# A change to a kernel

A Trainium2 kernel in raw Bass. Each change is traced through the code before it is run; then its result is given, and at the end why.

## The inputs

From the reference program:

~~~python
D_MODEL = 1024
BATCH = 1
SEQ = 512
DEPTH = 1
NSA_HEADS = 8
NSA_KV_GROUPS = 2
NSA_HEAD_DIM = 64
CMP_LEN = 32
CMP_STRIDE = 16
CMP_HIDDEN = 256
SEL_BLOCK = 64
SEL_TOPK = 16
WINDOW = 512
MLA_HEADS = 8
MLA_NOPE = 64
MLA_ROPE = 32
MLA_V = 64
MLA_Q_RANK = 384
MLA_KV_RANK = 256
ROPE_THETA = 10000.0
D_FF = 4 * D_MODEL
Q_BLOCK = 128
EPS = 1e-6
FORCE_BONUS = 1000.0
NSA_HG = NSA_HEADS // NSA_KV_GROUPS
NSA_Q_DIM = NSA_HEADS * NSA_HEAD_DIM
NSA_KV_DIM = NSA_KV_GROUPS * NSA_HEAD_DIM
IN_SPLITS = (NSA_Q_DIM, NSA_KV_DIM, NSA_KV_DIM, NSA_KV_DIM, NSA_KV_DIM, NSA_KV_DIM, NSA_KV_DIM,
             3 * NSA_HEADS, MLA_Q_RANK, MLA_KV_RANK, MLA_ROPE, D_MODEL, D_MODEL)
IN_DIM = sum(IN_SPLITS)
MIX_WIDTH = D_MODEL
M_HEADS = 4
M_HEAD_DIM = (MIX_WIDTH // 2) // M_HEADS
M_WIDTH = M_HEADS * M_HEAD_DIM
CONV_WIDTH = 4
CHUNK = 64
D_HEADS = 4
D_HEAD_DIM = (MIX_WIDTH // 2) // (2 * D_HEADS)
D_WIDTH = D_HEADS * 2 * D_HEAD_DIM
P_HEADS = 8
N_KEYS = 128
P_TOPK = 16
def setup_inputs(seed=0):
    out = dict(first_inputs(seed))
    for name, value in second_inputs(seed + 1).items():
        if name != "x":
            out[name + "_2"] = value
    return out
def setup_inputs(seed=0):
    import zlib
    import numpy as np
    out = dict(_drawn_inputs(seed))
    spreads = {}
    factors = {'b_ada': 3.286,
     'g_mix': 4.855,
     'pe_ck': 8.0,
     'w_ck1': 2.669,
     'pe_cv': 6.224,
     'g_cq': 8.0,
     'g_ckv': 8.0,
     'ada_b_2': 3.416,
     'norm1_g_2': 8.0,
     'conv_b_2': 25.184,
     'mlstm_norm_g_2': 8.0,
     'lambda_q1_2': 3.866,
     'lambda_k1_2': 3.61,
     'lambda_q2_2': 4.738,
     'lambda_k2_2': 4.072,
     'diff_norm_g_2': 8.0,
     'norm2_g_2': 8.0,
     'peer_w_query_2': 3.432,
     'peer_sub_keys_2': 3.425,
     'peer_u_2': 3.867,
     'peer_v_2': 3.453,
     'final_g_2': 8.416}
    for name, (base, spread) in spreads.items():
        noise = np.random.default_rng([zlib.crc32(name.encode()), seed]).standard_normal(out[name].shape)
        drawn = base * np.exp(spread * noise) if base else spread * noise
        out[name] = __import__('jax').numpy.asarray(drawn.astype(out[name].dtype))
    for name, factor in factors.items():
        out[name] = (out[name] * factor).astype(out[name].dtype)
    return out
~~~

## The kernel

This version passes the check below. Parts that the changes do not touch are left out, as marked.

~~~python
from contextlib import ExitStack
import numpy as np
import concourse.bass as bass
from concourse import mybir
ALU = mybir.AluOpType
ACT = mybir.ActivationFunctionType
AXX = mybir.AxisListType.X
F32 = mybir.dt.float32
U32 = mybir.dt.uint32
P = 128
D = 1024
S = 512
T = S // P
KD = D // P
FF = 4 * D
EPS = 1e-6
BIG = 1e30
# ... lines 18 to 23 left out
PH, PK, NKEY = 8, 16, 128
NEXP = NKEY * NKEY
NSLOT = PH * PK
# ... lines 27 to 48 left out
for _n in range(NPICK):
    _s = slot_of(_n)
    PREVIOUS[_n] = _seen.get(_s)
    TURN[_n] = 0 if PREVIOUS[_n] is None else TURN[PREVIOUS[_n]] + 1
# ... lines 53 to 67 left out
    for _mm, _ev in _blocks:
        _b, _m, _e = _b + 1, _m + _mm, _e + _ev
        MM_THROUGH.append(_m)
# ... lines 71 to 83 stand in the diff
    _o += _w
NCST = _o
NORMS = [("x", 8), ("cq", 3), ("ckv", 2), ("mid", 8), ("fin", 16), ("n2", 8)]
# ... lines 87 to 92 left out
def build(nc, ap, out):
    with ExitStack() as ctx:
        def sb(name, shape, dt=F32):
            return ctx.enter_context(nc.sbuf_tensor(name, shape, dt))
        def sem(name):
            return ctx.enter_context(nc.semaphore(name))
        PS = ctx.enter_context(nc.psum_tensor("PS", [P, 8, 512], F32))
        ring = [sb(f"ring{i}", [P, BLK]) for i in range(2)]
        xT = sb("xT", [P, KD, S])
        hT = sb("hT", [P, KD, S])
        prm = sb("prm", [P, NPRM])
        cst = sb("cst", [P, NCST])
        ones = sb("ones", [P, P])
        sq = sb("sq", [P, 2, S])
        stat = sb("stat", [P, 2 * P])
        modc = sb("modc", [P, 48])
        modc2 = sb("modc2", [P, 48])
        scl = sb("scl", [P, 16])
# ... lines 111 to 123 left out
        def prow(name, a=0, b=None, rows=slice(0, P)):
            w = dict(PARAMS)[name]
            return prm[rows, PCOL[name] + a:PCOL[name] + (w if b is None else b)]
        def const(name, rows=slice(0, P)):
            return cst[rows, CCOL[name]:CCOL[name] + dict(CONSTS)[name]]
        ident = const("ident")
        mask = const("mask")
# ... lines 131 to 156 left out
        adac = area(116, S)
        adaw2 = [area(68, BLK), area(84, BLK)]
        adas2 = area(100, 12, S)
# ... lines 160 to 216 left out
        prm_loaded, x_loaded, cst_loaded = sem("params_loaded"), sem("x_loaded"), sem("consts_loaded")
        ready = sem("constants_ready")
# ... lines 219 to 223 left out
        ada_first = [sem(f"ada_first{n}") for n in range(4)]
        ada_summed, ada_taken, ada_rowed, ada_copied = (
# ... lines 226 to 254 left out
        def tile(i):
            return slice(i * P, (i + 1) * P)
        def bank(b, n=512, rows=slice(0, P)):
# ... lines 258 to 264 stand in the diff
                if ready is not None:
                    ready(c)
                for gain in (1.0,) if second is None else (1.0, second(c)):
                    if b + i >= 2:
                        act.wait_ge(nrm_mm, b + i - 1)
                    act.activation(sq[:, i % 2, :], src(c), ACT.Square, scale=gain).then_inc(nrm_sq, 1)
                    i += 1
# ... lines 272 to 277 stand in the diff
                    act.activation(dst(c), dst(c), ACT.Identity, bias=shift(c)).then_inc(nrm_sh, 1)
        def norm_pe_chunk(pe, name, c, n):
            b, k = NORM0[name]
# ... lines 281 to 284 left out
            for q in range(4):
                ins = pe.matmul(PS[32 * q:32 * q + 32, 7, tile(o)], ones[:, 0:32], sq[:, c % 2, tile(q)],
# ... lines 287 to 294 left out
                norm_pe_chunk(pe, name, 2 * j - 3, 2 * KD)
            elif j >= 2:
                norm_pe_chunk(pe, name, j - 2, KD)
# ... lines 298 to 304 stand in the diff
            pe.wait_ge(nrm_sh, KD * SHIFTED.index(name) + c + 1)
        def norm_inverse(dve, name, n):
            b, k = NORM0[name]
            dve.wait_ge(nrm_mm, b + n)
            if b:
                dve.wait_ge(nrm_h, b)
# ... lines 311 to 319 stand in the diff
            norm_inverse(dve, name, n)
            norm_apply(dve, name, src, n, dst, gain)
        def ada_buffer(n):
            return (adaw + adaw2)[n] if n < 4 else (adaw if n < 12 else adaw2)[n % 2]
        def ada_column(n):
            return 4 * ((n + 2) % 4)
        def ada_total(n):
            return adas[:, n % 4, :] if n < 12 else adas2[:, n - 12, :]
        def ada_sum(dve, own, n, vec):
            if n < 4:
# ... lines 330 to 348 stand in the diff
                ins = pe.matmul(PS[:, 5 + n // 2, ada_column(n) + m:ada_column(n) + m + 1], ada_total(n)[:, tile(m)], ones[:, 0:1],
                                start=True, stop=True)
            ins.then_inc(ada_taken, 1)
# ... lines 352 to 364 stand in the diff
            own(dve.tensor_tensor(dst[:, c], sums, bias[:, c], ALU.add))
        def chunk_pe(pe, name, j, lhs, rhs, dst=None, n=512, pre=None):
            if EV0[name] + j >= 2:
                pe.wait_ge(evac, EV0[name] + j - 1)
            o = bank(j % 2, n) if dst is None else dst
            for a, (l, r) in enumerate(zip(lhs, rhs)):
                if pre is not None:
# ... lines 372 to 374 left out
        def layer_pe(pe, name, nblk, kc, act_in, pre=None, after=None):
            per = BLK // kc // P
            for n in range(nblk):
# ... lines 378 to 380 left out
                for m in range(per):
                    chunk_pe(pe, name, n * per + m, [w[:, k, m * P:(m + 1) * P] for k in range(kc)],
                             [act_in(k) for k in range(kc)], pre=pre if n == m == 0 else None)
                    if after is not None:
                        after(n * per + m)
        def layer_pe_loop(pe, name, nblk, kc, act_in, n=512, pre=None):
            per = BLK // kc // P
            with pe.Fori(0, nblk // 2) as i:
                for s in range(2):
                    pe.wait_ge(w_loaded[s], i * 16 + 16 * (BLOCK0[name] // 2 + 1))
                    w = ring[s][:, :].rearrange("p (k m) -> p k m", k=kc)
                    for m in range(per):
                        j = s * per + m
                        pe.wait_ge(evac, i * (2 * per) + EV0[name] + j - 1)
                        for k in range(kc):
                            if pre is not None and j == 0:
# ... lines 397 to 400 left out
        class Attention:
# ... lines 402 to 455 left out
            def act(self, act):
                U = self.units
                for u in range(len(U) + 10):
                    if u - 9 in self.last and self.out_act is not None:
                        t = U[u - 9]["tile"]
                        act.wait_ge(self.tok_turned, t + 1)
                        act.activation(self.out_act[:, :, tile(t)], bank(2 + u % 2).rearrange("p (c t) -> p c t", c=4),
                                       ACT.Copy).then_inc(self.tok_out, 1)
# ... lines 464 to 473 left out
                    if 0 <= v < len(U):
# ... lines 475 to 478 left out
                        act.activation(self.probT[0:r, v % 3, 0:n], PS[0:r, 2 + v % 2, 0:n], ACT.Copy).then_inc(self.copied, 1)
# ... lines 480 to 515 left out
        class Pairs:
# ... lines 517 to 558 left out
            def act(self, act):
                U = self.pairs
                for u in range(len(U) + 5):
# ... lines 562 to 566 left out
                    if 0 <= v < len(U):
                        for i, unit in enumerate(U[v]["units"]):
# ... lines 569 to 572 left out
                            act.activation(self.probT[0:r, 2 * (v % 2) + i, 0:n], PS[0:r, 4 + i, 0:n], ACT.Copy).then_inc(self.copied, 1)
# ... lines 574 to 668 left out
        class Differences:
# ... lines 670 to 718 left out
            def act(self, act):
                U = self.units
                for u in range(len(U) + 9):
# ... lines 722 to 729 left out
                    if 0 <= v < len(U):
# ... lines 731 to 734 left out
                        act.activation(probT2[:, v % 2, 0:n], bank(4, n), ACT.Copy).then_inc(self.copied, 1)
# ... lines 736 to 739 left out
            def dve(self, dve, own):
                U = self.units
                for u in range(len(U) + 9):
                    if u - 8 in self.last:
                        t = U[u - 8]["tile"]
                        dve.wait_ge(self.tok_turned, t + 1)
                        dve.tensor_scalar(catT[:, MH:2 * MH, tile(t)], bank(7).rearrange("p (c t) -> p c t", c=4),
                                          prow("dng"), 1.0 - 0.2, ALU.mult, ALU.mult).then_inc(self.tok_out, 1)
# ... lines 748 to 836 left out
        def gab_pe(pe, u):
            j, part = u // 2, u % 2
# ... lines 839 to 856 left out
        def on_pe_part(pe, u):
            j, part = u // 2, u % 2
# ... lines 859 to 877 left out
        def in2b_pe(pe, u):
            j, part = u // 2, u % 2
# ... lines 880 to 898 left out
        def out2_pe(pe, u):
            j, part = u // 2, u % 2
# ... lines 901 to 903 left out
            if part == 0:
# ... lines 905 to 909 left out
            for k in range(2 * part, 2 * part + 2):
                ins = pe.matmul(bank(6), w[:, k, tile(j % 4)], catT[:, k, :], start=(k == 0), stop=(k == 3))
            if part == 1:
# ... lines 913 to 918 left out
        def take_out2(dve, j, products):
            return dve.scalar_tensor_tensor(out=xT[:, j, :], in0=products, scalar=modc2[:, 16 + j:17 + j],
                                            in1=xT[:, j, :], op0=ALU.mult, op1=ALU.add)
# ... lines 922 to 935 left out
        v_dve, v_pe = sem("values_added_dve"), sem("values_added_pe")
        x_turned = sem("x_turned")
        gr_act = sem("gate_rows_act")
        gr_pe = sem("gate_rows_pe")
        lam_s, lam_e = sem("lam_sums"), sem("lam_exps")
        silu_c = sem("silu_c")
        tt_pe, tt_ev = sem("token_turned"), sem("token_copied")
        pk_ev, pk_top = sem("peer_scores_copied"), sem("peer_scores_used")
        pk_mx, pk_ex = sem("peer_gate_max"), sem("peer_gate_exp")
        landed = [sem(f"landed{j}") for j in range(10)]
        fg_loaded = sem("final_gain_loaded")
# ... lines 947 to 951 left out
        def _(sp):
            sp.wait_ge(ada_first[3], 16)
# ... lines 954 to 959 left out
                sp.dma_start(out[t * P:(t + 1) * P, :], acc[t % 2]).then_inc(stored, 16)
            sp.wait_ge(stored, 16 * T)
# ... lines 962 to 974 stand in the diff
                block_arrived(pe, g)
                w = ring[g % 2][:, :].rearrange("p (k m) -> p k m", k=KD)
                for m in range(4 if n < 3 else 2):
                    chunk_pe(pe, name, 4 * n + m, [w[:, k, tile(m)] for k in range(KD)], [hT[:, k, :] for k in range(KD)],
# ... lines 979 to 981 left out
            for t in range(T):
                chunk_pe(pe, name, 14 + t, [hT[:, k, tile(t)] for k in range(KD)],
                         [w[:, k, 256:512] for k in range(KD)], n=256)
                if t == 0:
                    norm_pe(pe, "cq", 3)
                if t == 1:
# ... lines 988 to 993 stand in the diff
                    ins.then_inc(g_turn, 1)
                    norm_spread_pe(pe, "ckv")
            fence(pe, "pe")
            for r in range(2):
# ... lines 998 to 1000 left out
                pe.wait_ge(c_win, 2 * r + 2)
                for l in range(16):
# ... lines 1003 to 1009 stand in the diff
                for hc in range(2):
                    ins = pe.transpose(PS[:, 4 + r, 62 * hc:62 * hc + 62], hsil[q, tile(hc)], ident[q, q])
                ins.then_inc(c_turn, 1)
            pe.wait_ge(c_copy, 1)
            for g in range(NG):
                for hc in range(2):
                    ins = pe.matmul(PS[g * DH:(g + 1) * DH, 0, 128:128 + NC], prow("ck2", hc * DH, (hc + 1) * DH),
# ... lines 1017 to 1019 left out
            for g in range(NG):
                for hc in range(2):
                    ins = pe.matmul(PS[0:NC, 1, 128 + g * DH:128 + (g + 1) * DH],
                                    hidv[:, hc * 62 + g * NC:hc * 62 + (g + 1) * NC],
                                    prow("cv2", hc * DH, (hc + 1) * DH), start=(hc == 0), stop=(hc == 1))
# ... lines 1025 to 1040 left out
            for t in range(T):
                chunk_pe(pe, "uq", 12 + t, [ckvT[:, k, tile(t)] for k in range(2)], [w[:, k, 512:1024] for k in range(2)],
                         dst=bank(4 + t % 2))
# ... lines 1044 to 1057 left out
            layer_pe_loop(pe, "fc1", 8, KD, lambda k: hT[:, k, :], pre=lambda k: normed(pe, "mid", k))
            fence(pe, "pe")
            def after_fc2(j):
                norm_after(pe, "fin", j)
                if j in (3, 5, 6):
# ... lines 1063 to 1069 stand in the diff
            norm_spread_pe(pe, "fin", 3, 0, 1)
            name = "in2a"
            for n in range(5):
# ... lines 1073 to 1075 left out
                for m in range(1 if n == 2 else 4):
                    j = 4 * n + m - (3 if n > 2 else 0)
                    if n == 3:
                        chunk_pe(pe, name, j, [hT[:, k, tile(m)] for k in range(KD)], [w[:, k, :] for k in range(KD)])
                    else:
                        chunk_pe(pe, name, j, [w[:, k, tile(m)] for k in range(KD)], [hT[:, k, :] for k in range(KD)],
                                 pre=(lambda k: normed(pe, "fin", k)) if j == 0 else None)
                    if j == 14:
                        pe.wait_ge(gr, 1)
                        for h in range(MH):
                            ins = pe.matmul(PS[:, 2 + h, :], const("sel", slice(0, 4))[:, tile(h)], grow[0:4, 4, :],
                                            start=True, stop=True)
                        ins.then_inc(gr_pe, 1)
                    if j == 15:
                        pe.wait_ge(gr_act, 3)
                        for t in range(T):
                            pe.transpose(PS[:, 6, 8 * t:8 * t + 4], grow[0:4, 6, tile(t)], ident[0:4, 0:4])
                            ins = pe.transpose(PS[:, 6, 8 * t + 4:8 * t + 8], grow[0:4, 7, tile(t)], ident[0:4, 0:4])
# ... lines 1094 to 1110 left out
            def turn(src, t, half, b):
# ... lines 1112 to 1114 left out
            for i, (half, c) in enumerate(QUERIES):
# ... lines 1116 to 1129 left out
                if i == 1:
                    for b in range(2):
                        turn(hT, 0, b, 6 + b).then_inc(tt_pe, 1)
# ... lines 1133 to 1142 left out
            def values(n0, n1):
                for n in range(n0, n1):
# ... lines 1145 to 1159 left out
            for t in range(T):
                n0, n1 = t * NSLOT, (t + 1) * NSLOT
                values(n0, t * NSLOT + 36)
                if t > 0:
                    pe.wait_ge(x_taken, t)
                if t + 1 < T:
                    for half in range(2):
                        ins = turn(hT, t + 1, half, half)
# ... lines 1168 to 1170 left out
                for half in range(2):
                    ins = turn(xT, t, half, half)
# ... lines 1173 to 1177 left out
        @block.scalar
        def _(act):
            own = Own(act, act_own)
# ... lines 1181 to 1192 stand in the diff
            for j in range(18):
                act.wait_ge(mm_done, MM0[n] + j + 1)
                if j < 14:
                    act.activation(zT[:, j, :], bank(j % 2), ACT.Copy).then_inc(evac, 1)
                else:
                    act.activation(vtok[:, j - 14, :], bank(j % 2, 256), ACT.Copy).then_inc(evac, 1)
                if j == 13:
                    norm_act(act, "cq", lambda c: zT[:, 8 + c, :], 3)
# ... lines 1201 to 1207 stand in the diff
                if j == 16:
                    act.wait_ge(g_turn, 1)
                    act.activation(gtok, PS[:, 6, 0:96], ACT.Copy)
            fence(act, "act")
            for r in range(2):
                q = slice(64 * r, 64 * r + 62)
# ... lines 1214 to 1218 left out
            for j in range(16):
                act.wait_ge(mm_done, MM0["uq"] + j + 1)
                if j < 8:
                    act.activation(qm[0:64, j, :], bank(j % 2)[0:64, :], ACT.Copy).then_inc(lifted, 1)
                    act.activation(km[64:96, j, :], krot[64:96, :], ACT.Copy)
                    g = gT[:, 2 * j:2 * j + 2, :]
                    act.activation(g, g, ACT.Sigmoid).then_inc(gt_sig, 2)
                elif j < 12:
                    act.activation(km[0:64, 2 * (j - 8), :], bank(j % 2)[0:64, :], ACT.Copy).then_inc(lifted, 1)
                elif j >= 14:
                    act.activation(vm[:, j - 12, :], bank(4 + j % 2), ACT.Copy).then_inc(lifted, 1)
# ... lines 1230 to 1232 left out
            act.activation(small(494, 1), ones[:, 0:1], ACT.Sqrt)
            norm_act(act, "mid", lambda c: xT[:, c, :], KD, lambda c: hT[:, c, :], lambda c: modc[:, 24 + c:25 + c],
                     ready=lambda c: act.wait_ge(evac, EV0["out1"] + c + 1))
# ... lines 1236 to 1241 left out
            norm_act(act, "fin", lambda c: xT[:, c, :], KD, lambda c: hT[:, c, :], lambda c: modc2[:, c:c + 1],
                     ready=lambda c: act.wait_ge(evac, EV0["fc2"] + c + 1), second=lambda c: prow("g_final", c, c + 1))
            n = "in2a"
            for j in range(17):
                act.wait_ge(mm_done, MM0[n] + j + 1)
                if j < 8:
                    ins = act.activation(uT[:, j, 3:S + 3], bank(j % 2), ACT.Copy)
# ... lines 1249 to 1263 left out
                if j == 12:
                    act.wait_ge(gr, 1)
                    act.activation(grow[0:4, 6, :], grow[0:4, 5, :], ACT.Copy, scale=-1.0).then_inc(gr_act, 1)
# ... lines 1267 to 1269 left out
                if j == 15:
                    act.wait_ge(gr_pe, 1)
                    act.activation(abc, PS[:, 2:6, :], ACT.Copy).then_inc(gr_act, 1)
# ... lines 1273 to 1280 left out
            norm_act(act, "n2", lambda c: xT[:, c, :], KD, lambda c: hT[:, c, :], lambda c: modc2[:, 24 + c:25 + c],
                     ready=lambda c: act.wait_ge(evac, EV0["out2"] + 8 + c + 1))
            def copy_h2(b):
                act.wait_ge(tt_pe, b + 1)
                act.activation(h2tok[0][:, b * 512:(b + 1) * 512], bank(6 + b), ACT.Copy).then_inc(tt_ev, 1)
# ... lines 1286 to 1290 left out
            def copy_scores(t):
                act.wait_ge(sk_done, PH + t)
                act.wait_ge(pk_top, t)
                act.activation(sc.rearrange("p (a b c) n -> p b a (c n)", a=2, b=4),
                               PS[:, 2:6, :].rearrange("p b (a n) -> p b a n", a=2), ACT.Copy).then_inc(pk_ev, 1)
            def weights(n0, n1):
                for n in range(n0, n1):
                    t, e = n // NSLOT, n % NSLOT
                    if n % PK == 0:
                        act.wait_ge(gate_ok, n // PK + 1)
                    act.wait_ge(dot_ok, n + 1)
                    own(act.activation(dots[:, e:e + 1], dots[:, e:e + 1], ACT.Gelu))
                    act.activation(wexp[:, t, e:e + 1], dots[:, e:e + 1], ACT.Copy, scale=gate[:, t, e:e + 1]).then_inc(wexp_ok, 1)
                    if on_pe(n):
# ... lines 1305 to 1308 left out
                        act.activation(diag[:, k % NDIAG, :], ident, ACT.Copy, scale=wexp[:, t, e:e + 1]).then_inc(diag_ok, 1)
# ... lines 1310 to 1316 left out
                    if t < T - 1 and e == 40:
# ... lines 1318 to 1321 left out
                        act.activation(h2tok[(t + 1) % 2].rearrange("p (a n) -> p a n", a=2), PS[:, 0:2, :],
                                       ACT.Copy).then_inc(tt_ev, 1)
            for i, (half, c) in enumerate(QUERIES):
                act.wait_ge(mm_done, MM0["pq"] + i + 1)
                act.activation(pqt[:, c, 256 * half:256 * half + 256], bank(i % 2, 256), ACT.Copy).then_inc(evac, 1)
                h = SCORES_AFTER.get(i)
                if h is not None:
                    act.wait_ge(sk_done, h + 1)
                    act.activation(sc[:, 2 * h:2 * h + 2, :].rearrange("p a n -> p (a n)"),
                                   PS[:, 2 + h % 4, (h // 4) * 256:(h // 4 + 1) * 256], ACT.Copy).then_inc(pk_ev, 1)
# ... lines 1332 to 1341 left out
            act.activation(g2row[:, :, :], PS[:, 6:8, :], ACT.Copy).then_inc(g2_ev, 1)
# ... lines 1343 to 1346 left out
        def _(dve):
            own = Own(dve, dve_own)
            dve.memset(ones[:, :], 1.0).then_inc(ready, 1)
            dve.wait_ge(prm_loaded, 16)
            for n in range(3):
                ada_sum(dve, own, n, lambda k: prow("c", k, k + 1))
            ada_bias(dve, own, modc, slice(8, 16), 2, PS[:, 5, 8:16], prow("b_ada"))
            own(dve.scalar_tensor_tensor(out=scl[:, 0:8], in0=modc[:, 8:16], scalar=1.0, in1=prow("g_mix"),
# ... lines 1355 to 1362 stand in the diff
            for r in range(2):
                src = zT[:, 6 + r, :]
                for g in range(NG):
                    dve.tensor_copy(stk[r][0:64, g, :], src[g * DH:(g + 1) * DH, :]).then_inc(c_stk, 1)
                    dve.tensor_copy(stk[r][64:128, g, 0:S - 1], src[g * DH:(g + 1) * DH, 1:S]).then_inc(c_stk, 1)
                dve.wait_ge(c_stk, 4 * r + 4)
                for a in range(2):
                    tok = stk[r].rearrange("p g (j s) -> p g j s", s=16)[:, :, a:a + NC, 0:16:2]
                    pos = prow("pek" if r == 0 else "pev", 8 * a, 8 * a + 8)
                    for g in range(NG):
                        ins = dve.tensor_tensor(win[r][:, 8 * a:8 * a + 8, g, :], tok[:, g, :, :].rearrange("p j b -> p b j"),
                                                pos.unsqueeze(2).to_broadcast([P, 8, NC]), ALU.add)
                    ins.then_inc(c_win, 1)
            rope_k, rope_s = slice(64, 96), slice(96, 128)
            def rotate(src, dst):
                own(dve.tensor_tensor(rt[rope_k, 0, :], src[rope_k, :], const("rope", rope_k), ALU.mult))
                own(dve.tensor_tensor(rt[rope_k, 1, :], src[rope_s, :], const("rope", rope_s), ALU.mult))
                return dve.tensor_tensor(dst, rt[rope_k, 0, :], rt[rope_k, 1, :], ALU.add)
            norm_dve(dve, "cq", lambda c: zT[:, 8 + c, :], 3, lambda c: cqT[:, c, :], lambda c: prow("g_cq", c, c + 1))
# ... lines 1382 to 1388 stand in the diff
            dve.wait_ge(c_mm, 1)
            own(dve.tensor_copy(kcT, PS[:, 0, 128:128 + NC]))
            dve.wait_ge(c_mm, 2)
# ... lines 1392 to 1416 left out
            def residual(name, mod, gcol, before=None, done=0):
                for j in range(8):
                    if before is not None:
                        before(j)
                    dve.wait_ge(mm_done, MM0[name] + done + j + 1)
                    dve.scalar_tensor_tensor(out=xT[:, j, :], in0=bank(j % 2), scalar=mod[:, gcol + j:gcol + j + 1],
                                             in1=xT[:, j, :], op0=ALU.mult, op1=ALU.add).then_inc(evac, 1)
            residual("out1", modc, 16)
            own(dve.scalar_tensor_tensor(out=scl[:, 0:8], in0=modc[:, 32:40], scalar=1.0, in1=prow("g_mlp"),
                                         op0=ALU.add, op1=ALU.mult))
            norm_dve(dve, "mid", lambda c: xT[:, c, :], KD, lambda c: hT[:, c, :], lambda c: scl[:, c:c + 1])
# ... lines 1428 to 1436 left out
            def second_ada(j):
                if j < 6:
# ... lines 1439 to 1449 stand in the diff
            b, k = NORM0["fin"]
            dve.wait_ge(nrm_mm, b + 2 * KD)
            dve.wait_ge(nrm_h, b)
            own.mark(dve.tensor_scalar(stat[:, P:2 * P], bank(7, P), EPS / D, EPS * EPS, ALU.mult, ALU.add))
            own(dve.tensor_scalar(stat[:, 0:P], bank(7, P), 1.0 / D, EPS, ALU.mult, ALU.add))
            dve.scalar_tensor_tensor(out=stat[:, P:2 * P], in0=PS[:, 7, P:2 * P], scalar=1.0 / D, in1=stat[:, P:2 * P],
                                     op0=ALU.mult, op1=ALU.add).then_inc(nrm_ms, 1)
            dve.wait_ge(nrm_rt, k + 1)
            for part in (1, 0):
                dve.reciprocal(stat[:, tile(part)], stat[:, tile(part)]).then_inc(nrm_inv, 1)
            dve.wait_ge(nrm_spread, ROOTS_BEFORE["fin"] + 1)
            for c in range(KD):
                dve.scalar_tensor_tensor(out=hT[:, c, :], in0=xT[:, c, :], scalar=scl[:, c:c + 1], in1=bank(2),
# ... lines 1463 to 1465 left out
            for c in range(KD):
                dve.scalar_tensor_tensor(out=xT[:, c, :], in0=xT[:, c, :], scalar=prow("g_final", c, c + 1), in1=bank(3),
                                         op0=ALU.mult, op1=ALU.mult).then_inc(nrm_h, 1)
            own(dve.memset(uT[:, :, 0:3], 0.0))
            for c in range(8):
                dve.wait_ge(evac, EV0["in2a"] + c + 1)
                for j in range(4):
                    wj = prow("convw", 4 * c + j, 4 * c + j + 1)
                    src = uT[:, c, j:j + S]
                    if j == 0:
                        own(dve.tensor_scalar(qk2[:, c, :], src, wj, None, ALU.mult))
                    else:
                        ins = dve.scalar_tensor_tensor(out=qk2[:, c, :], in0=src, scalar=wj, in1=qk2[:, c, :],
# ... lines 1479 to 1483 left out
            f = slice(32, 36)
            own(dve.tensor_scalar(grow[f, 0, :], zG[f, :], prow("gb_f", rows=f), None, ALU.add))
# ... lines 1486 to 1489 left out
            r4 = slice(0, 4)
# ... lines 1491 to 1493 left out
            own(dve.scalar_tensor_tensor(out=grow[r4, 4, :], in0=zG[r4, :], scalar=prow("gb_i", rows=r4), in1=grow[r4, 2, :],
                                         op0=ALU.add, op1=ALU.subtract))
# ... lines 1496 to 1499 left out
                own(dve.tensor_tensor_reduce(otmp[:, 0:64], prow("lam", 128 * a, 128 * a + 64), prow("lam", 128 * a + 64, 128 * a + 128),
                                             1.0, 0.0, ALU.mult, ALU.add, lamc[:, a:a + 1]))
# ... lines 1502 to 1524 left out
            def pick_keys(t, h):
# ... lines 1526 to 1542 left out
                if h == PH - 1:
                    dve.sem_inc(pk_top, 1)
# ... lines 1545 to 1571 left out
            def pick(head, piece):
# ... lines 1573 to 1616 left out
            for head, piece in ((0, 0), (0, 1), (0, 2), (1, 0), (0, 3)):
                pick(head, piece)
            done = 0
            for n in range(NPICK):
# ... lines 1621 to 1625 left out
                if n in (1, 3, 5):
                    pick(1, (n + 1) // 2)
                if n % 4 == 1 and n // PK + 2 < NHEAD:
                    pick(n // PK + 2, n % PK // 4)
# ... lines 1630 to 1634 left out
                    value(n)
            for step in range(5):
                last(T - 1, step)
# ... lines 1638 to 1644 stand in the diff
                    for e in ("pe", "act", "dve"):
                        pool.wait_ge(stage_done[e], MIX_FENCE)
                pool.wait_ge(ada_summed, n - 3 if n < 6 else n - 1)
                pool.dma_start(ada_buffer(n), ap["ada"][n]).then_inc(ada_loaded[n % 2], 16)
            for n in range(NPICK):
                t, e, j = n // NSLOT, n % NSLOT, slot_of(n)
                if n % PK == 0:
                    pool.wait_ge(experts_ok, n // PK + 1)
# ... lines 1653 to 1655 left out
                if m is not None and on_pe(m):
                    pool.wait_ge(v_pe, PE_BEFORE[m] + 1)
                elif m is not None:
# ... lines 1659 to 1661 left out
def lay_out(inp):
    f32 = np.float32
    w = {k: np.asarray(v) for k, v in inp.items()}
    w = {k: (v[0] if k not in ("g_final", "final_g_2") else v) for k, v in w.items()}
    def kparts(m, k):
        return m.reshape(k, P, m.shape[1]).transpose(1, 0, 2)
    def block(m, k):
        b = np.zeros((P, BLK), f32)
# ... lines 1670 to 1679 left out
        wi, np.cumsum([512, 128, 128, 128, 128, 128, 128, 24, 384, 256, 32, D]).tolist(), axis=1)
    qch = [q[:, h * DH:(h + 1) * DH] for c in range(HG) for h in (c, HG + c)]
    in1 = np.concatenate(qch + [ks, kw, kc, vc, qd, kvd, zg, np.zeros((D, 40), f32), kr, swap(kr), vs, vw], axis=1)
# ... lines 1683 to 1689 left out
    gates = np.concatenate([mi, np.zeros((D, 28), f32), mf, np.zeros((D, 476), f32)], axis=1)
# ... lines 1691 to 1703 left out
        return v.reshape(-1, P).T
    def rows(v, at):
        a = np.zeros((P, 1), f32)
# ... lines 1707 to 1713 stand in the diff
        convb=cols(w["conv_b_2"]), mng=cols(w["mlstm_norm_g_2"]), dng=cols(w["diff_norm_g_2"]),
        ck2=kparts(w["w_ck2"], 2).reshape(P, 128), cv2=kparts(w["w_cv2"], 2).reshape(P, 128),
        pek=w["pe_ck"].reshape(16, P).T, pev=w["pe_cv"].reshape(16, P).T,
        gb_i=rows(w["mlstm_gate_b_2"][:4], 0), gb_f=rows(w["mlstm_gate_b_2"][4:], 32),
        g_final=cols(w["g_final"]), lam=np.broadcast_to(lam, (P, 256)))
    return {
        "wstream": np.stack(stream), "ada": np.stack(ada), "params": np.concatenate([params[n] for n, _ in PARAMS], axis=1),
        "xT": w["x"].T.reshape(KD, P, S).transpose(1, 0, 2), "fgrow": np.broadcast_to(w["final_g_2"], (P, D)),
        "subkeys": keys.reshape(P, 16, NKEY), "peer_uv": np.concatenate([w["peer_u_2"], w["peer_v_2"]], axis=1),
    }
def shape_tables():
    f32 = np.float32
    p = np.arange(P)[:, None]
    back = p - (np.arange(S)[None, :] - (S - P))
    mask = np.where(back >= 0, 0.0, -BIG)
    slope = 2.0 ** -(np.arange(NH) + 1.0)
    alibi = np.where(back[:, None, :] >= 0, -8.0 * slope[None, :, None] * back[:, None, :], -BIG)
    t = np.arange(T)[None, :, None] * P + p[:, :, None]
    far = t - (np.arange(NC) * CMP_STRIDE + CMP_END0)[None, None, :]
    biasc = np.where(far[:, :, None, :] >= 0, -8.0 * slope[None, None, :, None] * far[:, :, None, :], -BIG)
    inv = (f32(10000.0) ** (-np.arange(16, dtype=f32) / f32(16))).astype(f32)
    ang = (np.arange(S, dtype=f32)[None, :] * inv[:, None]).astype(f32)
    rope = np.zeros((P, S))
    rope[64:80], rope[80:96] = np.cos(ang), np.cos(ang)
    rope[96:112], rope[112:128] = -np.sin(ang), np.sin(ang)
# ... lines 1739 to 1750 stand in the diff
    import concourse.bacc as bacc
    from concourse.bass_utils import run_bass_kernel_spmd
    nc = bacc.Bacc("TRN2", target_bir_lowering=False, num_devices=1)
# ... lines 1754 to 1759 left out
~~~

## The check

Each version is built for the chip and then run in the instruction-level simulator with its race detector on. The run must end, and the outputs must be finite and agree with the reference within bounds. A version can fail by a data race, a semaphore race, a deadlock, NaN or inf, wrong values, a read of memory that it has not written, or a refusal by the build. The simulator fills memory that was never written with NaN and refuses most reads of bytes that still belong to an earlier tile.

## Change 1, to the kernel above

~~~diff
--- before.py
+++ after.py
@@ -71,13 +71,13 @@
 NBLK = _b
 PARAMS = [("c", 8), ("b_ada", 48), ("g_mix", 8), ("g_mlp", 8), ("g_cq", 3), ("g_ckv", 2), ("c2", 8),
           ("ada_b2", 48), ("n1g", 8), ("n2g", 8), ("convw", 32), ("convb", 8), ("mng", 4), ("dng", 1),
-          ("ck2", 128), ("cv2", 128), ("pek", 16), ("pev", 16), ("gb_i", 1), ("gb_f", 1), ("g_final", 8), ("lam", 256)]
+          ("ck2", 128), ("cv2", 128), ("pek", 16), ("pev", 16), ("gb_i", 1), ("gb_f", 1), ("g_final", 8), ("lam", 256), ("quad", 12), ("pick", 34)]
 PCOL, _o = {}, 0
 for _n, _w in PARAMS:
     PCOL[_n] = _o
     _o += _w
 NPRM = _o
-CONSTS = [("ident", 128), ("mask", 512), ("rope", 512), ("sel", 512), ("iota", 16), ("quad", 12), ("pick", 34)]
+CONSTS = [("ident", 128), ("mask", 512), ("rope", 512), ("sel", 512), ("iota", 16)]
 CCOL, _o = {}, 0
 for _n, _w in CONSTS:
     CCOL[_n] = _o
@@ -258,7 +258,7 @@
             return PS[rows, b, 0:n]
         def block_arrived(pe, n):
             pe.wait_ge(w_loaded[n % 2], 16 * (n // 2 + 1))
-        def norm_act(act, name, src, n, dst=None, shift=None, ready=None, second=None):
+        def norm_act(act, name, src, n, dst=None, shift=None, ready=None, second=None, between=None):
             b, k = NORM0[name]
             i = 0
             for c in range(n):
@@ -272,6 +272,8 @@
             act.wait_ge(nrm_ms, k + 1)
             m = P if second is None else 2 * P
             act.activation(stat[:, 0:m], stat[:, 0:m], ACT.Sqrt).then_inc(nrm_rt, 1)
+            if between is not None:
+                between()
             if shift is not None:
                 for c in range(n):
                     act.wait_ge(nrm_h, b + c + 1)
@@ -298,7 +300,7 @@
         def norm_spread_pe(pe, name, b=2, part=0, nth=0):
             pe.wait_ge(nrm_inv, ROOTS_BEFORE[name] + nth + 1)
             for q in range(4):
-                ins = pe.matmul(PS[:, b, tile(q)], const("quad")[:, q:q + 1].to_broadcast([P, P]), stat[:, tile(part)],
+                ins = pe.matmul(PS[:, b, tile(q)], prow("quad")[:, q:q + 1].to_broadcast([P, P]), stat[:, tile(part)],
                                 start=True, stop=True)
             ins.then_inc(nrm_spread, 1)
         def normed(pe, name, c):
@@ -311,9 +313,11 @@
             dve.tensor_scalar(stat[:, 0:P], bank(7, P), 1.0 / (n * P), EPS, ALU.mult, ALU.add).then_inc(nrm_ms, 1)
             dve.wait_ge(nrm_rt, k + 1)
             dve.reciprocal(stat[:, 0:P], stat[:, 0:P]).then_inc(nrm_inv, 1)
-        def norm_apply(dve, name, src, n, dst, gain):
+        def norm_apply(dve, name, src, n, dst, gain, between=None):
             dve.wait_ge(nrm_spread, ROOTS_BEFORE[name] + 1)
             for c in range(n):
+                if between is not None and c == 4:
+                    between()
                 dve.scalar_tensor_tensor(out=dst(c), in0=src(c), scalar=gain(c), in1=bank(2),
                                          op0=ALU.mult, op1=ALU.mult).then_inc(nrm_h, 1)
         def norm_dve(dve, name, src, n, dst, gain):
@@ -330,19 +334,35 @@
                 dve.wait_ge(ada_first[n], 16)
             else:
                 dve.wait_ge(ada_loaded[n % 2], 16 * (n // 2 - 1))
-            if 4 <= n < 8:
+            if n in (4, 5):
                 dve.wait_ge(ada_taken, n - 3)
-            if 8 <= n < 12:
-                dve.wait_ge(ada_rowed, 1)
+            if 6 <= n < 12:
+                dve.wait_ge(ada_rowed, 1 if n < 8 else 2)
+            count = 4 if n in (2, 3) else KD
             w = ada_buffer(n).rearrange("p (k m) -> p k m", k=KD)
             total = ada_total(n)
             own(dve.tensor_scalar(total, w[:, 0, :], vec(0), None, ALU.mult))
-            for k in range(1, KD):
+            for k in range(1, count):
                 ins = dve.scalar_tensor_tensor(out=total, in0=w[:, k, :], scalar=vec(k), in1=total,
                                                op0=ALU.mult, op1=ALU.add)
-                if k < KD - 1:
+                if k < count - 1:
                     own(ins)
             ins.then_inc(ada_summed, 1)
+        def ada_second_half(pe, n):
+            pe.wait_ge(ada_first[n], 16)
+            w = ada_buffer(n).rearrange("p (k m) -> p k m", k=KD)
+            for k in range(4, KD):
+                pe.matmul(PS[32 * (n - 2):32 * (n - 1), 4, :], prow("c", k, k + 1).to_broadcast([P, 32]), w[:, k, :],
+                          start=(k == 4), stop=False)
+        def ada_first_half(pe):
+            for n in (2, 3):
+                pe.wait_ge(ada_summed, n + 1)
+                ins = pe.matmul(PS[32 * (n - 2):32 * (n - 1), 4, :], ones[:, 0:32], ada_total(n), start=False, stop=True)
+            ins.then_inc(ada_rowed, 1)
+            pe.wait_ge(ada_copied, 1)
+            for m in range(4):
+                ins = pe.matmul(PS[:, 6, m:8:4], adac[0:64, tile(m)], prow("quad")[0:64, 0:2], start=True, stop=True)
+            ins.then_inc(ada_taken, 1)
         def ada_take(pe, n):
             pe.wait_ge(ada_summed, n + 1)
             for m in range(4):
@@ -352,13 +372,13 @@
         def ada_rows(pe, n0, row, last):
             pe.wait_ge(ada_summed, n0 + 4)
             for q in range(4):
-                ins = pe.matmul(PS[32 * q:32 * q + 32, 4, :], const("pick")[:, 2 - row:34 - row], ada_total(n0 + q),
+                ins = pe.matmul(PS[32 * q:32 * q + 32, 4, :], prow("pick")[:, 2 - row:34 - row], ada_total(n0 + q),
                                 start=(row == 0), stop=last)
             ins.then_inc(ada_rowed, 1)
         def ada_columns(pe, nth, src, dst, nrow):
             pe.wait_ge(ada_copied, nth)
             for m in range(4):
-                ins = pe.matmul(dst[:, m:16 * nrow:4], src[:, tile(m)], const("quad")[:, 0:4 * nrow], start=True, stop=True)
+                ins = pe.matmul(dst[:, m:16 * nrow:4], src[:, tile(m)], prow("quad")[:, 0:4 * nrow], start=True, stop=True)
             ins.then_inc(ada_taken, 1)
         def ada_bias(dve, own, dst, c, done, sums, bias):
             dve.wait_ge(ada_taken, done)
@@ -962,13 +982,14 @@
         @block.tensor
         def _(pe):
             pe.wait_ge(ready, 1)
+            pe.wait_ge(prm_loaded, 16)
             ada_take(pe, 0)
             norm_pe(pe, "x", KD)
             ada_take(pe, 1)
-            ada_take(pe, 2)
-            pe.wait_ge(cst_loaded, 16)
+            ada_second_half(pe, 2)
             norm_spread_pe(pe, "x")
-            ada_take(pe, 3)
+            ada_second_half(pe, 3)
+            ada_first_half(pe)
             name = "in1"
             for n in range(4):
                 g = BLOCK0[name] + n
@@ -988,6 +1009,7 @@
                     norm_spread_pe(pe, "cq")
                     norm_pe(pe, "ckv", 2)
                 if t == 2:
+                    pe.wait_ge(cst_loaded, 16)
                     pe.wait_ge(g_sig, 1)
                     for q in range(T):
                         ins = pe.transpose(PS[:, 6, 24 * q:24 * q + 24], sq[0:24, 0, tile(q)], ident[0:24, 0:24])
@@ -1003,7 +1025,7 @@
                     ins = pe.matmul(PS[64 * r:64 * r + 62, 2 + r, 0:256], win[r][:, l, :, :].rearrange("p g j -> p (g j)"), w[:, l, :],
                                     start=(l == 0), stop=(l == 15))
                 ins.then_inc(mm_done, 1)
-            ada_columns(pe, 1, adac, PS[:, 1, 256:288], 2)
+            ada_columns(pe, 2, adac, PS[:, 1, 256:288], 2)
             for r in range(2):
                 q = slice(64 * r, 64 * r + 62)
                 pe.wait_ge(c_hid, r + 1)
@@ -1063,7 +1085,7 @@
                     i = (3, 5, 6).index(j)
                     ada_rows(pe, 12 + 4 * i, i, i == 2)
             layer_pe(pe, "fc2", 8, 32, lambda k: aT[:, k, :], after=after_fc2)
-            ada_columns(pe, 2, adas2[:, 0, :], PS[:, 5, 0:48], 3)
+            ada_columns(pe, 3, adas2[:, 0, :], PS[:, 5, 0:48], 3)
             norm_after(pe, "fin", 8)
             norm_after(pe, "fin", 9)
             norm_spread_pe(pe, "fin", 2, 1, 0)
@@ -1181,12 +1203,14 @@
             act.dma_start(prm[:, :], ap["params"]).then_inc(prm_loaded, 16)
             act.wait_ge(prm_loaded, 16)
             act.activation(scl[:, 8:16], prow("c2"), ACT.Silu).then_inc(silu_c, 1)
-            act.wait_ge(ada_first[0], 16)
-            act.dma_start(xT[:, :, :], ap["xT"]).then_inc(x_loaded, 16)
-            act.dma_start(cst[:, :], ap["consts"]).then_inc(cst_loaded, 16)
             act.wait_ge(x_loaded, 16)
-            norm_act(act, "x", lambda c: xT[:, c, :], KD, lambda c: hT[:, c, :], lambda c: modc[:, c:c + 1])
+            def copy_shift_rows():
+                act.wait_ge(ada_rowed, 1)
+                act.activation(adac[0:64, :], PS[0:64, 4, :], ACT.Copy).then_inc(ada_copied, 1)
+            norm_act(act, "x", lambda c: xT[:, c, :], KD, lambda c: hT[:, c, :], lambda c: modc[:, c:c + 1],
+                     between=copy_shift_rows)
             act.wait_ge(ada_summed, 4)
+            act.wait_ge(ada_rowed, 1)
             for dst, src in ((alibi, ap["alibi"]), (biasc, ap["biasc"])):
                 act.dma_start(dst, src).then_inc(tables, 16)
             n = "in1"
@@ -1201,7 +1225,7 @@
                 if j == 14:
                     norm_act(act, "ckv", lambda c: zT[:, 11 + c, :], 2)
                 if j == 15:
-                    act.wait_ge(ada_rowed, 2)
+                    act.wait_ge(ada_rowed, 3)
                     act.activation(adac, bank(4), ACT.Copy).then_inc(ada_copied, 1)
                     act.wait_ge(nrm_mm, NORM0["mid"][0])
                     act.activation(sq[0:24, 0, :], zT[0:24, 13, :], ACT.Sigmoid).then_inc(g_sig, 1)
@@ -1355,8 +1379,8 @@
                                          op0=ALU.add, op1=ALU.mult))
             norm_inverse(dve, "x", KD)
             ada_sum(dve, own, 3, lambda k: prow("c", k, k + 1))
-            ada_bias(dve, own, modc, slice(0, 8), 4, PS[:, 6, 0:8], prow("b_ada"))
-            norm_apply(dve, "x", lambda c: xT[:, c, :], KD, lambda c: hT[:, c, :], lambda c: scl[:, c:c + 1])
+            norm_apply(dve, "x", lambda c: xT[:, c, :], KD, lambda c: hT[:, c, :], lambda c: scl[:, c:c + 1],
+                       between=lambda: ada_bias(dve, own, modc, slice(0, 8), 3, PS[:, 6, 0:8], prow("b_ada")))
             for n in range(4, 12):
                 ada_sum(dve, own, n, lambda k: prow("c", k, k + 1))
             dve.wait_ge(evac, EV0["in1"] + 8)
@@ -1382,7 +1406,7 @@
             norm_dve(dve, "ckv", lambda c: zT[:, 11 + c, :], 2, lambda c: ckvT[:, c, :], lambda c: prow("g_ckv", c, c + 1))
             fence(dve, "dve")
             own(rotate(zT[:, 13, :], krot[rope_k, :]))
-            ada_bias(dve, own, modc, slice(16, 48), 5, PS[:, 1, 256:288], prow("b_ada"))
+            ada_bias(dve, own, modc, slice(16, 48), 4, PS[:, 1, 256:288], prow("b_ada"))
             for r in range(2):
                 dve.wait_ge(c_turn, r + 1)
                 dve.tensor_copy(hid if r == 0 else hidv, PS[:, 4 + r, 0:124]).then_inc(c_copy, 1)
@@ -1439,11 +1463,11 @@
                     for n in (12 + 2 * j, 13 + 2 * j):
                         ada_sum(dve, own, n, lambda k: scl[:, 8 + k:9 + k])
                 if j == 7:
-                    dve.wait_ge(ada_rowed, 5)
+                    dve.wait_ge(ada_rowed, 6)
                     dve.tensor_copy(adas2[:, 0, :], bank(4)).then_inc(ada_copied, 1)
             dve.wait_ge(silu_c, 1)
             residual("fc2", modc, 40, second_ada)
-            ada_bias(dve, own, modc2, slice(0, 48), 6, PS[:, 5, 0:48], prow("ada_b2"))
+            ada_bias(dve, own, modc2, slice(0, 48), 5, PS[:, 5, 0:48], prow("ada_b2"))
             own(dve.scalar_tensor_tensor(out=scl[:, 0:8], in0=modc2[:, 8:16], scalar=1.0, in1=prow("n1g"),
                                          op0=ALU.add, op1=ALU.mult))
             own(dve.tensor_tensor(scl[:, 0:8], scl[:, 0:8], prow("g_final"), ALU.mult))
@@ -1638,7 +1662,10 @@
         @block.gpsimd
         def _(pool):
             for n in range(4):
+                if n == 2:
+                    pool.dma_start(xT[:, :, :], ap["xT"]).then_inc(x_loaded, 16)
                 pool.dma_start(ada_buffer(n), ap["ada"][n]).then_inc(ada_first[n], 16)
+            pool.dma_start(cst[:, :], ap["consts"]).then_inc(cst_loaded, 16)
             pool.wait_ge(w_loaded[0], 16)
             for n in range(4, 24):
                 if n == 12:
@@ -1707,7 +1734,13 @@
         a[at:at + len(v), 0] = v
         return a
     lam = np.concatenate([w["lambda_q1_2"], w["lambda_k1_2"], w["lambda_q2_2"], w["lambda_k2_2"]])
+    quad = np.zeros((P, 12), f32)
+    for i in range(3):
+        quad[[i, 32 + i, 64 + i, 96 + i], 4 * i + np.arange(4)] = 1.0
+    pick = np.zeros((P, 34), f32)
+    pick[:, 2] = 1.0
     params = dict(
+        quad=quad, pick=pick,
         c=cols(w["c"]), b_ada=cols(w["b_ada"]), g_mix=cols(w["g_mix"]), g_mlp=cols(w["g_mlp"]), g_cq=cols(w["g_cq"]),
         g_ckv=cols(w["g_ckv"]), c2=cols(w["c_2"]), ada_b2=cols(w["ada_b_2"]), n1g=cols(w["norm1_g_2"]),
         n2g=cols(w["norm2_g_2"]), convw=w["conv_w_2"].reshape(4, 8, P).transpose(2, 1, 0).reshape(P, 32),
@@ -1739,12 +1772,7 @@
     sel = np.zeros((P, S))
     for h in range(4):
         sel[h, h * P:(h + 1) * P] = 1.0
-    quad = np.zeros((P, 12))
-    for i in range(3):
-        quad[[i, 32 + i, 64 + i, 96 + i], 4 * i + np.arange(4)] = 1.0
-    pick = np.zeros((P, 34))
-    pick[:, 2] = 1.0
-    tab = dict(quad=quad, pick=pick, ident=np.eye(P), mask=mask, rope=rope, sel=sel, iota=np.broadcast_to(np.arange(PK), (P, PK)))
+    tab = dict(ident=np.eye(P), mask=mask, rope=rope, sel=sel, iota=np.broadcast_to(np.arange(PK), (P, PK)))
     return {"consts": np.concatenate([tab[n] for n, _ in CONSTS], axis=1).astype(f32), "alibi": alibi.astype(f32),
             "biasc": biasc.astype(f32)}
 def kernel(**inputs):
~~~

### Trace

1. Hunks in order.
- PARAMS/CONSTS: "quad" (12) and "pick" (34) move from `cst` to `prm`.
- `norm_act`: new `between`, run after the Sqrt and before the shift loop.
- `norm_spread_pe`, `ada_rows`, `ada_columns`: read `prow(...)` instead of `const(...)`.
- `norm_apply`: new `between`, run at c == 4.
- `ada_sum`: new waits for n = 6..11; n = 2, 3 sum only four of the eight k.
- New `ada_second_half` and `ada_first_half`: PS bank 4 quadrants 0 and 1, `adac[0:64]`, PS bank 6 columns 0..7, semaphores `ada_rowed`, `ada_copied`, `ada_taken`.
- PE prologue: waits `prm_loaded`, takes the new path for n = 2, 3; `cst_loaded` wait moves to t == 2.
- ACT prologue: `xT` and `consts` DMAs leave; `copy_shift_rows` enters; an extra `ada_rowed` wait precedes the tables.
- DVE: `ada_bias` for `modc[:, 0:8]` moves from before `norm_apply` to inside it; counts 4/5/6 become 3/4/5.
- Pool: issues `xT` before ada block 2, and `consts` after block 3.
- Host: `quad` and `pick` are built in `lay_out`.

2. Moved tables. `params = dict(quad=quad, pick=pick, ...)` is concatenated in PARAMS order, so `prow("quad")` is filled by the params DMA. PE now has `pe.wait_ge(prm_loaded, 16)` first, which orders every later PE read of quad, pick and c. `prm` grows by 46 floats and `cst` shrinks by 46. Space is unchanged.

3. Does the first `ident` read by PE still follow `cst_loaded`? The added wait stands directly ahead of the t == 2 transposes using `ident[0:24, 0:24]`. For constants, printed earlier PE work uses ones and prm only. The printed part closes; left-out readers cannot be judged.

4. Arithmetic of the split. For n = 2, DVE forms `total` over k = 0..3. PE adds k = 4..7 with a [P, 32] broadcast of c as the stationary operand, giving every row of the quadrant the sum over p of c times w. Then `ones[:, 0:32]` with `ada_total(n)` adds the other half. The first matmul has `start=(k == 4)`, the others start=False. n = 2 writes partitions 0..31 and n = 3 writes 32..63: different quadrants. The Trainium skill's page on PSUM says `first_mm` clears bits per bank and quadrant, so n = 3's start leaves n = 2's open group intact. This closes.

5. Column extraction. `quad[0:64, 0:2]` has a one at row 0, column 0 and at row 32, column 1. Output `PS[:, 6, m:8:4]` is columns m and m+4, so n = 2 fills 0..3 and n = 3 fills 4..7. The old `ada_column(2)` = 0 and `ada_column(3)` = 4 agree. The lhsT [64, 128] and rhs [64, 2] share K = 64. Legal.

6. Counts. `ada_taken`: takes 0 and 1 give 1, 2; first half gives 3; the two `ada_columns` give 4 and 5. Consumers wait 2, 3, 4, 5. `ada_rowed`: 1 from the first half, 2 and 3 from the early row groups, 4..6 from the fc2 groups. Consumers wait 1, 3, 6. `ada_copied`: 1, 2, 3 against waits 1, 2, 3. These agree.

7. Buffer reuse. Slots of `adas`: n = 4, 5 reuse slots 0, 1 after `ada_taken` 1, 2; n = 6, 7 reuse 2, 3 after `ada_rowed` 1, which is attached to the last matmul reading them; n = 8..11 wait for 2. Bank 4 is restarted by `ada_rows` only after PE has passed `ada_copied` 1. The tables DMA waits for `ada_rowed` 1, so PE's reads of blocks 2, 3 are finished. Whether `area(116, S)` collides with `adaw` or `adas` this early depends on left-out lines.

8. Can the prologue deadlock? PE: take 0, squares, take 1, second half 2, spread, second half 3, first half. DVE: sums 0..2, bias at 2, inverse, sum 3, applies 0..3, bias at 3. ACT: squares, Sqrt, wait `ada_rowed` 1, copy, shifts. PE's first half needs `ada_summed` 4, which DVE supplies before waiting on `ada_taken` 3. ACT's copy needs no `nrm_h`. No cycle.

9. Who writes `modc[:, 0:8]` before ACT reads it? ACT's reader is `act.activation(dst(c), dst(c), ACT.Identity, bias=shift(c))`, with shift `modc[:, c:c + 1]`, and its only guard is `act.wait_ge(nrm_h, b + c + 1)`. Formerly DVE did the bias add before any apply, so `nrm_h` at 1 came from a later DVE instruction. Now the loop is:
- c = 0..3: apply, each incrementing `nrm_h`, needing only `nrm_spread`;
- c = 4: `ada_bias(..., slice(0, 8), 3, ...)`, then apply 4.
For "x", ACT at c = 0 needs `nrm_h` at b + 1, met by the first apply. That says nothing of the bias add, which comes four applies later.

10. Does `copy_shift_rows` order it another way? ACT waits `ada_rowed` 1, copies bank 4 to `adac` and increments `ada_copied`. The add lies downstream: `ada_copied` 1, four PE matmuls, `ada_taken` 3, then the DVE add. ACT never waits for `ada_taken` or for the add. After its copy it goes to c = 0. Applies 0..3 need `nrm_spread`, which PE issues before its first half, so they can already be done. ACT reads `modc[:, 0]`, perhaps `[:, 1..3]`, while the DVE write of `modc[:, 0:8]` is still pending. The earlier add wrote columns 8..15 only, so no printed line has filled columns 0..7.

11. For c = 4..7, `nrm_h` at b + 5 follows the add on DVE, as formerly. The unordered pairs are ACT reads of columns 0..3 against the DVE write. The bytes read early are unwritten.

12. Weighing. Counts, arithmetic, reuse and prologue order close. The `between` at c == 4 leaves four ACT reads of `modc` without any order against the DVE write, on every schedule. With the race detector on, a data race is the likeliest report; NaN from the unwritten bias columns is the rival.

Verdict before the run: it fails with a data race (chance of passing: 4 in 100).

### Result

The version read memory that it had not written, or went out of bounds.

~~~text
RuntimeError: Attempt to read data for sbuf tensor modc (id: 15) accessed memory that's uninitialized
~~~

## Trying a fix

Steps 9 to 11 found it: the uninitialized `modc` in the message is the bias of the first ScalarE shifts. A repair must order them after the add; a wait for `nrm_h` at 5 beyond its base, following the copy, keeps the vector overlap.

~~~diff
--- before.py
+++ after.py
@@ -1208,4 +1208,5 @@
                 act.wait_ge(ada_rowed, 1)
                 act.activation(adac[0:64, :], PS[0:64, 4, :], ACT.Copy).then_inc(ada_copied, 1)
+                act.wait_ge(nrm_h, NORM0["x"][0] + 5)
             norm_act(act, "x", lambda c: xT[:, c, :], KD, lambda c: hT[:, c, :], lambda c: modc[:, c:c + 1],
                      between=copy_shift_rows)
~~~

The fifth apply follows `ada_bias` on DVE, so its `nrm_h` increment puts every shift after the write of `modc[:, 0:8]`. The new wait cannot close a cycle: `ada_copied` is incremented before it, and PE then supplies `ada_taken` 3 without needing any shift. Counts and space stay as they are. The remaining risk is a fault in the left-out areas that the early read hid, or an `Own` that does not wait; the existing bias uses make the latter unlikely. Chance of passing: 86 in 100.

The patched version passed the check.

The run confirms that the wait ends the unwritten read; nothing was run on a chip. The wait cures the fault and keeps the add inside the apply loop. It orders slightly more than needed: shifts 0 to 3 also wait for apply 4, whose overlap with them is given up. "Every shift" means those of "x". That `Own` waits is a guess at left-out lines, as the forecast half admits. The other hunks were not tested alone.

## Why change 1 failed

The deciding rule is that a semaphore count orders a reader only after the work that precedes that increment. Counts `b + 1` to `b + 4` of `nrm_h` come from applies 0 to 3, ahead of the add. Before the change the add stood in front of the whole loop, so the first count already covered it.

The result on a chip could be wrong too (not run): the Trainium skill's page "Trainium Architecture — The Big Picture" calls unsynchronised access to the same memory by two engines a real hazard, and ACT could add stale bytes.

The trace in hindsight. Steps 9 to 11 reached the cause; step 12 went wrong by choosing the class: "With the race detector on, a data race is the likeliest report". It assumed, unchecked, that the detector speaks before the memory check, and left out the class for unwritten reads. Step 10 had already written "no printed line has filled columns 0..7", and the check as stated fails a read of memory that the version has not written. Those two together pointed to that class.

One smaller slip: step 9 says the add comes "four applies later" than the first apply; applies 1, 2 and 3 lie between, so three. Step 12's "on every schedule" is true of the missing order; the early read itself depends on timing: shift 0 waits for apply 0 and for ACT's own copy, while the add waits for apply 3 and for the PE matmuls that follow that copy.

To carry over. When a producer is moved into the middle of a loop whose per-iteration semaphore guarded its consumer, recheck the iterations before the insertion point. If the bytes had no earlier writer and the read can run before the write in the simulated schedule, weigh an unwritten read ahead of a data race.
